# A change to a kernel

A Trainium2 kernel in Tile. Each change is traced through the code before it is run; then its result is given, and at the end why.

## The inputs

From the reference program:

~~~python
D_MODEL = 1024
BATCH = 1
SEQ = 512
DEPTH = 2
HEAD_DIM = 64
N_TOK_HEADS = 12
N_KV_HEADS = 3
GQA_GROUP = N_TOK_HEADS // N_KV_HEADS
N_MEM_HEADS = 4
N_MEM = 256
Q_W = N_TOK_HEADS * HEAD_DIM
KV_W = N_KV_HEADS * HEAD_DIM
QM_W = N_MEM_HEADS * HEAD_DIM
IN_W = Q_W + 2 * KV_W + QM_W
MIX_WIDTH = Q_W + QM_W
D_FF = -(-8 * D_MODEL // (3 * 256)) * 256
N_MIXERS = 3
BLOCK = 128
A_RADIUS = 128
C_GROUPS = ((128, 1), (512, 4), (2048, 16))
ROPE_THETA = 500000.0
ROPE_DIMS = HEAD_DIM // 4
AXIAL_THETA = 10000.0
GRID_W = 64
EPS = 1e-6
N_A = (DEPTH + 2) // N_MIXERS
N_B = (DEPTH + 1) // N_MIXERS
ATTN_SCALE = HEAD_DIM ** -0.5
kernel_name = 'hybrid_interleaved_window_axial_dilated_encoder'
_drawn_inputs = setup_inputs
def setup_inputs(seed: int = 0) -> dict:
    key = jax.random.key(seed)
    ks = jax.random.split(key, 14)
    nrm = jax.random.normal
    f32 = jnp.float32
    return {
        'x': nrm(ks[0], (BATCH, SEQ, D_MODEL), f32),
        'mem': nrm(ks[1], (BATCH, N_MEM, D_MODEL), f32),
        'mem_norm_g': 1.0 + 0.02 * nrm(ks[2], (D_MODEL,), f32),
        'w_in': nrm(ks[3], (DEPTH, D_MODEL, IN_W), f32) * D_MODEL ** -0.5,
        'w_mem_kv': nrm(ks[4], (DEPTH, D_MODEL, 2 * QM_W), f32) * D_MODEL ** -0.5,
        'w_o': nrm(ks[5], (DEPTH, MIX_WIDTH, D_MODEL), f32) * MIX_WIDTH ** -0.5,
        'g_mix_pre': 1.0 + 0.02 * nrm(ks[6], (DEPTH, D_MODEL), f32),
        'g_mix_post': 1.0 + 0.02 * nrm(ks[7], (DEPTH, D_MODEL), f32),
        'attn_sink': 0.5 * nrm(ks[8], (N_A, N_TOK_HEADS), f32),
        'qk_norm_g': 1.0 + 0.02 * nrm(ks[9], (N_B, 2, HEAD_DIM), f32),
        'w_gate_up': nrm(ks[10], (DEPTH, D_MODEL, 2 * D_FF), f32) * D_MODEL ** -0.5,
        'w_down': nrm(ks[11], (DEPTH, D_FF, D_MODEL), f32) * D_FF ** -0.5,
        'g_ffn_pre': 1.0 + 0.02 * nrm(ks[12], (DEPTH, D_MODEL), f32),
        'g_ffn_post': 1.0 + 0.02 * nrm(ks[13], (DEPTH, D_MODEL), f32),
    }
def setup_inputs(seed=0):
    import zlib
    import numpy as np
    out = dict(_drawn_inputs(seed))
    spreads = {}
    factors = {'mem_norm_g': 4.064,
     'attn_sink': 64.0,
     'qk_norm_g': 8.0,
     'g_ffn_pre': 2.764,
     'g_ffn_post': 3.769}
    for name, (base, spread) in spreads.items():
        noise = np.random.default_rng([zlib.crc32(name.encode()), seed]).standard_normal(out[name].shape)
        drawn = base * np.exp(spread * noise) if base else spread * noise
        out[name] = __import__('jax').numpy.asarray(drawn.astype(out[name].dtype))
    for name, factor in factors.items():
        out[name] = (out[name] * factor).astype(out[name].dtype)
    return out
~~~

## The kernel

This version passes the check below.

~~~python
from contextlib import ExitStack
import numpy as np
import concourse.bass as bass
from concourse import mybir
F32 = mybir.dt.float32
F32R = mybir.dt.float32r
AF = mybir.ActivationFunctionType
OP = mybir.AluOpType
AX = mybir.AxisListType
P = 128
S = 512
NT = S // P
D = 1024
KD = D // P
DEPTH = 2
NH = 12
NG = 3
NMH = 4
HD = 64
NMEM = 256
DFF = 2816
NF = DFF // P
EPS = 1e-6
NPART = 2
BIG = 1e37
PACE = [dict(lag=1.75, vlag=0.514, jstep=0.2, kstep=0.5, klag=0.9, qoff=0.0, qlag=0.9, late=2.1),
        dict(lag=1.75, vlag=0.52, jstep=0.2, kstep=0.322, klag=1.386, qoff=0.0, qlag=0.9, late=1.541)]
def _unit_layout(w, k0, nk, c0, nc_):
    v = w[k0 * P:(k0 + nk) * P, c0:c0 + nc_].reshape(nk, P, nc_)
    return v.transpose(1, 0, 2).reshape(P, nk * nc_)
def _pack(w_in, w_mem_kv, w_o, w_gate_up, w_down):
    wkv = np.empty((DEPTH, 4, P, 768), np.float32)
    wq = np.empty((DEPTH, 4, 2, P, 1024), np.float32)
    wm = np.empty((DEPTH, 4, P, 1024), np.float32)
    wo = np.empty((DEPTH, 2, KD // 2, P, 1024), np.float32)
    wgu = np.empty((DEPTH, NF, 2, P, 1024), np.float32)
    wd = np.empty((DEPTH, 2, NF // 2, P, 1024), np.float32)
    for l in range(DEPTH):
        for u in range(4):
            wkv[l, u] = _unit_layout(w_in[l], 2 * u, 2, 768, 384)
            wm[l, u] = _unit_layout(w_mem_kv[l], 2 * u, 2, 0, 512)
        for c in range(4):
            c0 = 256 * c if c < 3 else 1152
            for u in range(2):
                wq[l, c, u] = _unit_layout(w_in[l], 4 * u, 4, c0, 256)
        for h in range(2):
            for u in range(KD // 2):
                wo[l, h, u] = _unit_layout(w_o[l], 2 * u, 2, 512 * h, 512)
            for u in range(NF // 2):
                wd[l, h, u] = _unit_layout(w_down[l], 2 * u, 2, 512 * h, 512)
        for f in range(NF):
            for b in range(2):
                wgu[l, f, b] = _unit_layout(w_gate_up[l], 0, KD, b * DFF + f * P, P)
    return dict(wkv=wkv, wq=wq, wm=wm, wo=wo, wgu=wgu, wd=wd)
def _tables():
    ident = np.eye(P, dtype=np.float32)
    r = np.arange(P)[:, None]
    c = np.arange(P)[None, :]
    mask = np.zeros((P, 3 * P), np.float32)
    mask[:, :P] = np.where(c >= r, 0.0, BIG)
    mask[:, 2 * P:] = np.where(c <= r, 0.0, BIG)
    def tab(pos, n, theta):
        e = (np.arange(0, n, 2, dtype=np.float32) / np.float32(n)).astype(np.float64)
        inv = (np.float64(theta) ** -e).astype(np.float32)
        ang = (pos.astype(np.float32)[:, None] * inv[None, :]).astype(np.float64)
        return np.cos(ang).astype(np.float32), np.sin(ang).astype(np.float32)
    pos = np.arange(S)
    ca, sa = tab(pos, 16, 500000.0)
    cr, sr = tab(pos // 64, 32, 10000.0)
    cc, sc = tab(pos % 64, 32, 10000.0)
    ta = np.stack([np.concatenate([ca, ca], 1), np.concatenate([-sa, sa], 1)])
    tb = np.stack([np.concatenate([cr, cr, cc, cc], 1), np.concatenate([-sr, sr, -sc, sc], 1)])
    ta = ta.reshape(2, NT, P, 16).transpose(2, 0, 1, 3).reshape(P, -1)
    tb = tb.reshape(2, NT, P, 64).transpose(2, 0, 1, 3).reshape(P, -1)
    return dict(ident=ident, mask=mask, ropea=np.ascontiguousarray(ta), ropeb=np.ascontiguousarray(tb))
def _rows(ap, n):
    return bass.AP(tensor=ap.tensor, offset=ap.offset, ap=[[0, P], [1, n]])
class Trunk:
    def __init__(self, tc, a):
        self.tc, self.nc, self.a = tc, tc.nc, a
    def pool(self, stack, name, side="left", **kw):
        return stack.enter_context(self.tc.tile_pool(name=name, bufs=1, side=side, reuse_waits="tile", **kw))
    def psum(self, stack, name):
        return stack.enter_context(self.tc.tile_pool(name=name, bufs=1, space=bass.MemoryType.PSUM,
                                                      reuse_waits="tile"))
    def unit(self, src, dst=None, put=None, x=0, pool=None):
        nc, n = self.nc, src.shape[-1]
        def load():
            raw = self.wraw.tile([P, 1024], F32, tag="raw", name="raw", bufs=3)
            hi, lo = [(pool or self.whl).tile([P, 1024], F32R, tag=z, name=f"w{z}", bufs=4) for z in ("hi", "lo")]
            nc.sync.dma_start(raw[:, :n], src)
            return raw, hi, lo
        def part(t, c0, c1):
            raw, hi, lo = t
            self.split(hi[:, c0:c1], lo[:, c0:c1], raw[:, c0:c1])
        if put is None:
            t = load()
            part(t, 0, n)
            return t[1:]
        box = []
        def first():
            box.append(load())
            dst.append(box[0][1:])
            part(box[0], 0, n // NPART)
        put(x, first)
        for z in range(1, NPART):
            put(x + z / 4, lambda z=z: part(box[0], z * n // NPART, (z + 1) * n // NPART))
    def mm3(self, out, lh, ll, rh, rl, first, last):
        mm = self.nc.tensor.matmul
        mm(out, lh, rh, start=first, stop=False)
        mm(out, lh, rl, start=False, stop=False)
        mm(out, ll, rh, start=False, stop=last)
    def split(self, hi, lo, src):
        self.nc.scalar.activation(hi, src, AF.Copy)
        self.nc.vector.tensor_sub(lo, src, hi.bitcast(F32))
    def split_scaled(self, hi, lo, src, r):
        self.nc.scalar.activation(hi, src, AF.Copy, scale=r)
        self.nc.vector.scalar_tensor_tensor(lo, src, r, hi.bitcast(F32), op0=OP.mult, op1=OP.subtract)
    def rstd(self, r, ss, n):
        g = self.nc.gpsimd
        g.tensor_scalar(r, ss, 1.0 / n, EPS, op0=OP.mult, op1=OP.add)
        g.tensor_tensor(r, r, self.mhalf[:, :r.shape[1]], op=OP.pow)
    def squares(self, x, ss, scratch):
        self.nc.scalar.activation(scratch, x, AF.Square, accum_out=ss)
    def norm_pool(self, stack):
        self.npool = self.pool(stack, "norm", side="right")
    def gain(self, src, tag):
        g = self.npool.tile([P, D], F32, tag=tag, name="gain", bufs=1)
        self.nc.sync.dma_start(g, _rows(src, D))
        return g
    def pre_norm(self, xt, g, his, los, t, scratch, nq=4, rs=None):
        nc = self.nc
        h = self.hbuf.tile([P, D], F32, tag="h", name="h", bufs=1)
        ss = self.small.tile([P, 1], F32, tag="ss", name="ss", bufs=4)
        r = rs[:, t:t + 1] if rs is not None else self.small.tile([P, 1], F32, tag="r", name="r", bufs=4)
        self.squares(xt, ss, scratch)
        self.rstd(r, ss, D)
        if rs is not None:
            nc.vector.tensor_mul(h, xt, g)
        else:
            nc.vector.scalar_tensor_tensor(h, xt, r, g, op0=OP.mult, op1=OP.mult)
        def turn():
            for b in range(2):
                tp = self.tps.tile([P, 4, P], F32, tag="t", name="tp", bufs=2)
                for k in range(4):
                    nc.tensor.transpose(tp[:, k], h[:, (4 * b + k) * P:(4 * b + k + 1) * P], self.ident)
                k0 = 4 * b
                sl = (slice(None), slice(k0 % nq, k0 % nq + 4), slice(t * P, (t + 1) * P))
                self.split(his[k0 // nq][sl], los[k0 // nq][sl], tp)
        return turn
    def scale_rows(self, rs):
        self.rs = rs
        self.rq = self.small.tile([P, NT], F32, tag="rq", name="rq", bufs=2)
        self.nc.gpsimd.tensor_scalar(self.rq, rs, -(HD ** -0.5), 1.0, op0=OP.mult, op1=OP.mult)
    def new_rs(self):
        return self.small.tile([P, NT], F32, tag="rs", name="rs", bufs=3)
    def new_hT(self):
        self.hT = [[self.hp.tile([P, 4, S], F32R, tag=f"h{q}{z}", name="hT", bufs=1) for q in range(2)]
                   for z in range(2)]
        return self.hT
    def hslice(self, z, k, c0, c1):
        return self.hT[z][k // 4][:, k % 4, c0:c1]
    def mk_tiles(self, pool):
        return dict(a=pool.tile([P, NMH, NMEM], F32R, name="kma", tag="kma"),
                    b=pool.tile([P, NMH, NMEM], F32R, name="kmb", tag="kmb"),
                    v=pool.tile([P, 2, NMH, P], F32R, name="vm", tag="vm"))
    def mem_kv(self, l, mk, mT, rs, stage):
        w = []
        def prod(m, st):
            if not w:
                w.extend(self.unit(self.a["wm"][l, u]) for u in range(4))
            ps = self.aps.tile([P, 512], F32, tag="acc", name="ps", bufs=2)
            for k in range(KD):
                ms = (slice(None), k, slice(m * P, (m + 1) * P))
                c = slice((k % 2) * 512, (k % 2) * 512 + 512)
                self.mm3(ps, mT[0][ms], mT[1][ms], w[k // 2][0][:, c], w[k // 2][1][:, c], k == 0, k == KD - 1)
            kv = ps.rearrange("p (z h d) -> p z h d", z=2, d=HD)
            st["k2"] = stage.tile([P, 4, P], F32R, tag="q2", name="k2", bufs=2)
            r = rs[:, m:m + 1]
            self.split_scaled(st["k2"][:, :, :HD], st["k2"][:, :, HD:], kv[:, 0], r)
            self.split_scaled(mk["v"][:, m, :, :HD], mk["v"][:, m, :, HD:], kv[:, 1], r)
        out = []
        for m in range(2):
            st = {}
            out += [lambda m=m, st=st: prod(m, st),
                    lambda m=m, st=st: self.keys(st["k2"], mk["a"], mk["b"], m, 4)]
        return out
    def keys(self, k2, ka, kb, t, n):
        nc = self.nc
        tp = self.tps.tile([P, 4, P], F32, tag="t", name="tp", bufs=2)
        for h in range(n):
            nc.tensor.transpose(tp[:, h], k2[:, h].bitcast(F32), self.ident)
        c = slice(t * P, (t + 1) * P)
        nc.scalar.activation(ka[:, :, c], tp[:, :n], AF.Copy)
        nc.vector.tensor_copy(kb[:HD, :, c], tp[HD:, :n])
        nc.vector.tensor_copy(kb[HD:, :, c], tp[:HD, :n])
    def rope_a(self, x, t, n):
        v = self.nc.vector
        tmp = self.core.tile([P, 4, 16], F32, tag="rt", name="rt", bufs=2)
        cs, sn = self.ropet[:, 0, t], self.ropet[:, 1, t]
        v.tensor_mul(tmp[:, :n, 0:8], x[:, :n, 8:16], sn[:, None, 0:8].to_broadcast([P, n, 8]))
        v.tensor_mul(tmp[:, :n, 8:16], x[:, :n, 0:8], sn[:, None, 8:16].to_broadcast([P, n, 8]))
        v.tensor_mul(x[:, :n, 0:16], x[:, :n, 0:16], cs[:, None, :].to_broadcast([P, n, 16]))
        v.tensor_add(x[:, :n, 0:16], x[:, :n, 0:16], tmp[:, :n])
    def rope_b(self, x, t, n, z):
        nc = self.nc
        v = nc.vector
        tmp = self.core.tile([P, 4, HD], F32, tag="rt", name="rt", bufs=2)
        ss = self.small.tile([P, 4], F32, tag="ss4", name="ss4", bufs=2)
        nc.scalar.activation(tmp[:, :n], x[:, :n], AF.Square)
        v.tensor_reduce(ss[:, :n], tmp[:, :n], axis=AX.X, op=OP.add)
        r = self.small.tile([P, 4], F32, tag="r4", name="r4", bufs=2)
        self.rstd(r[:, :n], ss[:, :n], HD)
        v.tensor_mul(x[:, :n], x[:, :n], r[:, :n, None].to_broadcast([P, n, HD]))
        gc, gs = self.gt[:, z, 0, t], self.gt[:, z, 1, t]
        for b in range(2):
            for h in range(2):
                o = slice(32 * b + 16 * h, 32 * b + 16 * h + 16)
                i = slice(32 * b + 16 * (1 - h), 32 * b + 16 * (1 - h) + 16)
                v.tensor_mul(tmp[:, :n, o], x[:, :n, i], gs[:, None, o].to_broadcast([P, n, 16]))
        v.tensor_mul(x[:, :n], x[:, :n], gc[:, None, :].to_broadcast([P, n, HD]))
        v.tensor_add(x[:, :n], x[:, :n], tmp[:, :n])
    def rope(self, l, x, t, n, z):
        if l == 0:
            self.rope_a(x, t, n)
        else:
            self.rope_b(x, t, n, z)
    def kv_pieces(self, l):
        nc = self.nc
        self.ka = self.core.tile([P, NG, S], F32R, name="ka", tag="ka")
        self.kb = self.core.tile([P, NG, S], F32R, name="kb", tag="kb")
        self.vs = self.core.tile([P, NT, NG, P], F32R, name="vs", tag="vs")
        w = [self.unit(self.a["wkv"][l, u]) for u in range(4)]
        def prod(t, st, u):
            if u == 0:
                st["ps"] = self.aps.tile([P, 512], F32, tag="acc", name="ps", bufs=2)
            ps = st["ps"]
            for k in (2 * u, 2 * u + 1):
                c = slice((k % 2) * 384, (k % 2) * 384 + 384)
                self.mm3(ps[:, :384], self.hslice(0, k, t * P, t * P + P), self.hslice(1, k, t * P, t * P + P),
                         w[u][0][:, c], w[u][1][:, c], k == 0, k == KD - 1)
            if u == 3:
                kv = ps[:, :384].rearrange("p (z h d) -> p z h d", z=2, d=HD)
                r = self.rs[:, t:t + 1]
                self.split_scaled(self.vs[:, t, :, :HD], self.vs[:, t, :, HD:], kv[:, 1], r)
                kx = self.core.tile([P, 4, HD], F32, tag="qx", name="kx", bufs=3)
                nc.scalar.activation(kx[:, :NG], kv[:, 0], AF.Copy, scale=r)
                self.rope(l, kx, t, NG, 1)
                st["k2"] = self.core.tile([P, 4, P], F32R, tag="q2", name="k2", bufs=3)
                self.split(st["k2"][:, :NG, :HD], st["k2"][:, :NG, HD:], kx[:, :NG])
        out = []
        for t in range(NT):
            st = {}
            out.append(([lambda t=t, st=st, u=u: prod(t, st, u) for u in range(4)],
                        lambda t=t, st=st: self.keys(st["k2"], self.ka, self.kb, t, NG)))
        return out
    def q_pieces(self, l, c, qTs, put, x0):
        nc = self.nc
        w = []
        for z in range(2):
            self.unit(self.a["wq"][l, c, z], w, put, x0 - 1.5 + z / 2)
        def prod(t, st, u):
            if c not in qTs:
                qTs[c] = self.core.tile([P, 4, S], F32R, tag="qT", name="qT", bufs=2)
            if u == 0:
                st["ps"] = self.aps.tile([P, 512], F32, tag="acc", name="ps", bufs=2)
            ps = st["ps"]
            for k in (2 * u, 2 * u + 1):
                cs = slice((k % 4) * 256, (k % 4) * 256 + 256)
                self.mm3(ps[:, :256], self.hslice(0, k, t * P, t * P + P), self.hslice(1, k, t * P, t * P + P),
                         w[k // 4][0][:, cs], w[k // 4][1][:, cs], k == 0, k == KD - 1)
            if u == 3:
                qx = self.core.tile([P, 4, HD], F32, tag="qx", name="qx", bufs=3)
                q = ps[:, :256].rearrange("p (h d) -> p h d", d=HD)
                if l == 1 and c < 3:
                    nc.scalar.activation(qx, q, AF.Copy, scale=self.rs[:, t:t + 1])
                else:
                    nc.scalar.activation(qx, q, AF.Copy, scale=self.rq[:, t:t + 1])
                if c < 3:
                    self.rope(l, qx, t, 4, 0)
                st["q2"] = self.core.tile([P, 4, P], F32R, tag="q2", name="q2", bufs=3)
                self.split(st["q2"][:, :, :HD], st["q2"][:, :, HD:], qx)
        def stage(t, st):
            if c:
                tp = self.aps.tile([P, 4, P], F32, tag="acc", name="tp", bufs=2)
            else:
                tp = self.tps.tile([P, 4, P], F32, tag="t", name="tp", bufs=2)
            for h in range(4):
                nc.tensor.transpose(tp[:, h], st["q2"][:, h].bitcast(F32), self.ident)
            nc.scalar.activation(qTs[c][:, :, t * P:(t + 1) * P], tp, AF.Copy)
        out = []
        for t in range(NT):
            st = {}
            out.append(([lambda t=t, st=st, u=u: prod(t, st, u) for u in range(4)],
                        lambda t=t, st=st: stage(t, st)))
        return out
    def score(self, hd, i):
        nc = self.nc
        nk, sink = hd["nk"], hd["sink"]
        if i == 0:
            hd["rng"] = [(max(0, z - 1), min(NT, z + 2)) if sink is not None else (0, nk) for z in range(NT)]
            hd["nm"] = self.small.tile([P, 4], F32, tag="nm", name="nm", bufs=4)
            hd["den"] = self.small.tile([P, 4], F32, tag="den", name="den", bufs=4)
            hd["p"] = []
        nm, den = hd["nm"], hd["den"]
        k0, k1 = hd["rng"][i]
        n = (k1 - k0) * P
        s = self.aps.tile([P, 512], F32, tag="s", name="s", bufs=3)
        qi = hd["q"]()[:, i * P:(i + 1) * P]
        nc.tensor.matmul(s[:, :n], qi, hd["ka"][:, k0 * P:k1 * P], start=True, stop=False)
        nc.tensor.matmul(s[:, :n], qi, hd["kb"][:, k0 * P:k1 * P], start=False, stop=True)
        w = 3 * P if sink is not None else nk * P
        p = self.core.tile([P, w], F32, tag=f"p{nk}", name="p", bufs=self.pbufs[nk])
        src = s
        if sink is not None:
            off = (k0 - i + 1) * P
            nc.vector.tensor_tensor_reduce(p[:, :n], s[:, :n], self.mask[:, off:off + n], scale=1.0,
                                           scalar=self.nsink[:, sink:sink + 1], op0=OP.add, op1=OP.min,
                                           accum_out=nm[:, i:i + 1])
            src = p
        else:
            nc.vector.tensor_reduce(nm[:, i:i + 1], s[:, :n], axis=AX.X, op=OP.min)
        nc.scalar.activation(p[:, :n], src[:, :n], AF.Exp, bias=nm[:, i:i + 1], scale=-1.0,
                             accum_out=den[:, i:i + 1])
        hd["p"].append(p)
        if i < NT - 1:
            return
        rd = self.small.tile([P, 4], F32, tag="rd", name="rd", bufs=4)
        if sink is not None:
            es = self.small.tile([P, 4], F32, tag="es", name="es", bufs=3)
            nc.scalar.activation(es, nm, AF.Exp, bias=self.sink[:, sink:sink + 1], scale=1.0)
            nc.vector.tensor_add(den, den, es)
        nc.vector.reciprocal(rd, den)
        for z, (k0, k1) in enumerate(hd["rng"]):
            n = (k1 - k0) * P
            self.pooled = nc.gpsimd.tensor_scalar(hd["p"][z][:, :n], hd["p"][z][:, :n], rd[:, z:z + 1], 1.0,
                                                  op0=OP.mult, op1=OP.mult)
    def turn(self, hd, j):
        nc = self.nc
        qs = [i for i in range(NT) if hd["rng"][i][0] <= j < hd["rng"][i][1]]
        m = len(qs)
        tp = self.tps.tile([P, 4, P], F32, tag="t", name="tp", bufs=2)
        for z, i in enumerate(qs):
            jj = j - hd["rng"][i][0]
            nc.tensor.transpose(tp[:, z], hd["p"][i][:, jj * P:(jj + 1) * P], self.ident)
        th = self.core.tile([P, 4, P], F32R, tag="th", name="th", bufs=4)
        tl = self.core.tile([P, 4, P], F32R, tag="tl", name="tl", bufs=4)
        self.split(th[:, :m], tl[:, :m], tp[:, :m])
        hd[j] = (qs[0] * P, (qs[-1] + 1) * P, th[:, :m].rearrange("p a b -> p (a b)"),
                 tl[:, :m].rearrange("p a b -> p (a b)"))
    def value(self, hd, j):
        nc = self.nc
        if j == 0:
            hd["o"] = self.aps.tile([P, S], F32, tag="pv", name="o", bufs=1)
        o, hg = hd["o"], hd["hg"]
        c0, c1, th, tl = hd[j]
        last = j == hd["nk"] - 1
        nc.tensor.matmul(o[:, c0:c1], hd["v"][j], th, start=(j == 0), stop=False, skip_group_check=True)
        nc.tensor.matmul(o[:, c0:c1], hd["v"][j], tl, start=False, stop=last, skip_group_check=True)
        if not last:
            return
        odd = hg % 2
        here = slice(HD, P) if odd else slice(0, HD)
        there = slice(0, HD) if odd else slice(HD, P)
        tmp = self.core.tile([P, S], F32, tag="tmp", name="tmp", bufs=2)
        nc.scalar.activation(tmp[here], o[there], AF.Copy)
        nc.vector.tensor_add(self.tok[here, hg // 2], o[here], tmp[here])
    def consts(self, glob, tmp):
        nc, a = self.nc, self.a
        self.ropet = glob.tile([P, 2, NT, 16], F32, name="ropet")
        nc.gpsimd.dma_start(self.ropet.rearrange("p a t d -> p (a t d)"), a["ropea"])
        self.sink = glob.tile([P, NH], F32, name="sink")
        self.nsink = glob.tile([P, NH], F32, name="nsink")
        nc.gpsimd.dma_start(self.sink, _rows(a["attn_sink"], NH))
        nc.gpsimd.tensor_scalar(self.nsink, self.sink, -1.0, 1.0, op0=OP.mult, op1=OP.mult)
        rt = tmp.tile([P, 2, NT, HD], F32, name="ropeb")
        nc.gpsimd.dma_start(rt.rearrange("p a t d -> p (a t d)"), a["ropeb"])
        g = tmp.tile([P, 2, HD], F32, name="qkg")
        nc.gpsimd.dma_start(g.rearrange("p z d -> p (z d)"), _rows(a["qk_norm_g"], 2 * HD))
        nc.gpsimd.tensor_scalar(g[:, 0], g[:, 0], -(HD ** -0.5), 1.0, op0=OP.mult, op1=OP.mult)
        self.gt = glob.tile([P, 2, 2, NT, HD], F32, name="gt")
        for z in range(2):
            nc.gpsimd.tensor_mul(self.gt[:, z, 0], rt[:, 0], g[:, z, None, :].to_broadcast([P, NT, HD]))
            for b in range(2):
                for h in range(2):
                    o = slice(32 * b + 16 * h, 32 * b + 16 * h + 16)
                    i = slice(32 * b + 16 * (1 - h), 32 * b + 16 * (1 - h) + 16)
                    nc.gpsimd.tensor_mul(self.gt[:, z, 1, :, o], rt[:, 1, :, o],
                                         g[:, z, None, i].to_broadcast([P, NT, 16]))
    def mixer(self, l, mk, late):
        nc = self.nc
        pc = PACE[l]
        if l == 0:
            self.mask = self.core.tile([P, 3 * P], F32, name="mask", tag="mask")
            nc.gpsimd.dma_start(self.mask, self.a["mask"])
        self.pbufs = {4: 12 if l == 0 else 10, 2: 6}
        qT, items = {}, []
        def put(x, f):
            items.append((x, len(items), f))
        def lay(tiles, x0, dx, lag):
            for t, (prods, last) in enumerate(tiles):
                for u, f in enumerate(prods):
                    put(x0 + (t + u / len(prods)) * dx, f)
                put(x0 + (t + 1) * dx + lag, last)
        def heads():
            for hg in range(NH + NMH):
                c, h = divmod(hg, 4)
                hd = dict(hg=hg, q=lambda c=c, h=h: qT[c][:, h], sink=hg if l == 0 and c < 3 else None)
                if c < 3:
                    hd.update(nk=NT, ka=self.ka[:, c], kb=self.kb[:, c], v=[self.vs[:, j, c] for j in range(NT)])
                else:
                    hd.update(nk=2, ka=mk["a"][:, h], kb=mk["b"][:, h], v=[mk["v"][:, j, h] for j in range(2)])
                for i in range(NT):
                    put(hg + i / 4, lambda hd=hd, i=i: self.score(hd, i))
                for j in range(hd["nk"]):
                    x = hg + pc["lag"] + j * (pc["jstep"] if c < 3 else 2 * pc["jstep"])
                    put(x, lambda hd=hd, j=j: self.turn(hd, j))
                    put(x + pc["vlag"], lambda hd=hd, j=j: self.value(hd, j))
        if True:
            def reload():
                with self.tc.issue_after(self.pooled.ins):
                    for z in "abv":
                        nc.gpsimd.dma_start(mk[z], self.spill[z])
            for z, f in enumerate(late):
                put(-8 * pc["kstep"] - 1 + (pc["late"] + z) * pc["kstep"], f)
            lay(self.kv_pieces(l), -8 * pc["kstep"] - 1, pc["kstep"], pc["klag"])
            lay(self.q_pieces(l, 0, qT, put, -4 * pc["kstep"] - 1), -4 * pc["kstep"] - 1, pc["kstep"], pc["klag"])
            for c in range(1, 4):
                x0 = 4 * c - 5 + pc["qoff"]
                lay(self.q_pieces(l, c, qT, put, x0), x0, 1, pc["qlag"])
            if l:
                put(1, reload)
            heads()
            for _, _, f in sorted(items, key=lambda z: z[:2]):
                f()
    def post_norm(self, t, o, y, ss, g, gn, resid, dst, rs):
        nc = self.nc
        xt = self.npool.tile([P, D], F32, tag="x", name="xt", bufs=2)
        nc.sync.dma_start(xt, resid[t])
        r = self.small.tile([P, 1], F32, tag="ro", name="ro", bufs=4)
        nc.gpsimd.tensor_tensor(r, ss[:, 0:1], ss[:, 1:2], op=OP.add)
        self.rstd(r, r, D)
        for h in range(2):
            c = slice(512 * h, 512 * h + 512)
            nc.vector.scalar_tensor_tensor(y[:, c], o[h], r, g[:, c], op0=OP.mult, op1=OP.mult)
        nc.vector.tensor_add(y, y, xt)
        nc.sync.dma_start(dst[t], y)
        if gn is not None:
            return self.pre_norm(y, gn, self.hT[0], self.hT[1], t, xt, rs=rs)
    def new_y(self):
        return self.npool.tile([P, D], F32, tag="y", name="y", bufs=2)
    def prod(self, ps, get, nk, k, t, wu):
        c = slice((k % 2) * 512, (k % 2) * 512 + 512)
        self.mm3(ps, get(0, k, t), get(1, k, t), wu[0][:, c], wu[1][:, c], k == 0, k == nk - 1)
    def mix_out(self, get, w, wpool, gpost, gpre, resid, dst):
        g, gn = self.gain(gpost, "gpost"), self.gain(gpre, "gpre")
        wu = [[self.unit(w[h, u], pool=wpool if h else None) for u in range(4)] for h in range(2)]
        self.new_hT()
        late = []
        for t in range(NT):
            ps = [self.mps.tile([P, 512], F32, tag="mm", name="ps", bufs=6) for _ in range(2)]
            ss = self.small.tile([P, 2], F32, tag="ss2", name="ss2", bufs=4)
            y = self.new_y()
            for h in range(2):
                for k in range(KD):
                    self.prod(ps[h], get, KD, k, t, wu[h][k // 2])
                self.squares(ps[h], ss[:, h:h + 1], y[:, 512 * h:512 * h + 512])
            late.append(self.post_norm(t, ps, y, ss, g, gn, resid, dst, None))
            if t:
                late.pop(0)()
        return late
    def ffn_out(self, get, w, gpost, gpre, resid, dst, rs):
        nc = self.nc
        g = self.gain(gpost, "gpost")
        gn = self.gain(gpre, "gpre") if gpre is not None else None
        o0 = [self.npool.tile([P, 512], F32, tag=f"o{t}", name="o0", bufs=1) for t in range(NT)]
        ss = self.small.tile([P, NT, 2], F32, tag="sso", name="sso", bufs=2)
        nu = NF // 2
        for h in range(2):
            ps = [self.mps.tile([P, 512], F32, tag="mm", name="ps", bufs=6) for _ in range(NT)]
            tail = nu - 4 if h else nu
            for u in range(tail):
                wu = self.unit(w[h, u])
                for t in range(NT):
                    for k in (2 * u, 2 * u + 1):
                        self.prod(ps[t], get, NF, k, t, wu)
            if h == 0:
                for t in range(NT):
                    nc.vector.tensor_copy(o0[t], ps[t])
                    self.squares(ps[t], ss[:, t, 0:1], self.new_y()[:, :512])
        wu = [self.unit(w[1, u]) for u in range(tail, nu)]
        if gn is not None:
            self.new_hT()
        late = []
        for t in range(NT):
            for k in range(2 * tail, NF):
                self.prod(ps[t], get, NF, k, t, wu[k // 2 - tail])
            y = self.new_y()
            self.squares(ps[t], ss[:, t, 1:2], y[:, 512:])
            late.append(self.post_norm(t, [o0[t], ps[t]], y, ss[:, t], g, gn, resid, dst, rs))
            if gn is not None and t:
                late.pop(0)()
        if rs is not None:
            self.scale_rows(rs)
        return late
    def ffn(self, l, fpool, late):
        nc = self.nc
        F = [[fpool.tile([P, 2, S], F32R, tag=f"f{q}{z}", name="f", bufs=1) for q in range(NF // 2)]
             for z in range(2)]
        w = {}
        def gate_up(f, c0, c1, pg):
            for b in range(2):
                for k in range(KD):
                    s = slice(k * P, (k + 1) * P)
                    self.mm3(pg[b][:, c0:c1], w[f][b][0][:, s], w[f][b][1][:, s], self.hslice(0, k, c0, c1),
                             self.hslice(1, k, c0, c1), k == 0, k == KD - 1)
        def act(f, c0, c1, pg):
            sl = self.npool.tile([P, D], F32, tag="y", name="sl", bufs=2)
            nc.scalar.activation(sl[:, c0:c1], pg[0][:, c0:c1], AF.Silu)
            nc.vector.tensor_mul(sl[:, c0:c1], sl[:, c0:c1], pg[1][:, c0:c1])
            self.split(F[0][f // 2][:, f % 2, c0:c1], F[1][f // 2][:, f % 2, c0:c1], sl[:, c0:c1])
        def banks():
            return [self.mps.tile([P, 512], F32, tag="mm", name="pg", bufs=6) for _ in range(2)]
        def units(f):
            w[f] = [self.unit(self.a["wgu"][l, f, b]) for b in range(2)]
        pgs = []
        for f in range(2):
            units(f)
            pgs.append(banks())
            gate_up(f, 0, 256, pgs[f])
        for z in late:
            z()
        for f in range(2):
            gate_up(f, 256, 512, pgs[f])
            act(f, 0, 512, pgs[f])
        for f in range(2, NF):
            units(f)
            pg = banks()
            gate_up(f, 0, 512, pg)
            act(f, 0, 512, pg)
        return lambda z, k, t: F[z][k // 2][:, k % 2, t * P:(t + 1) * P]
    def start(self, mk, tokp):
        nc, a = self.nc, self.a
        with ExitStack() as st:
            tmp = self.pool(st, "memtmp")
            mT = [tmp.tile([P, KD, NMEM], F32R, name=f"mT{z}") for z in range(2)]
            mk1 = self.mk_tiles(tmp)
            gm = self.gain(a["mem_norm_g"], "gpost")
            g0 = self.gain(a["g_mix_pre"][0], "gpre")
            rm, rs = self.new_rs(), self.new_rs()
            for m in range(2):
                xt = self.npool.tile([P, D], F32, tag="x", name="xt", bufs=2)
                nc.sync.dma_start(xt, a["mem"][0, m * P:(m + 1) * P])
                self.pre_norm(xt, gm, [mT[0]], [mT[1]], m, tmp.tile([P, D], F32, tag="scr", name="scr", bufs=2), nq=KD, rs=rm)()
            self.new_hT()
            steps = self.mem_kv(0, mk, mT, rm, tmp) + self.mem_kv(1, mk1, mT, rm, tmp)
            xs = []
            for t in range(NT):
                steps[2 * t]()
                xt = self.npool.tile([P, D], F32, tag="y", name="xt", bufs=2)
                nc.sync.dma_start(xt, a["x"][0, t * P:(t + 1) * P])
                xs.append(self.pre_norm(xt, g0, self.hT[0], self.hT[1], t, tmp.tile([P, D], F32, tag="scr", name="scr", bufs=2), rs=rs))
                if t:
                    steps[2 * t - 1]()
                    xs.pop(0)()
            self.scale_rows(rs)
            steps[-1]()
            self.consts(self.glob, tmp)
            for z in "abv":
                nc.gpsimd.dma_start(self.spill[z], mk1[z])
        return xs
    def run(self):
        tc, nc, a = self.tc, self.nc, self.a
        with ExitStack() as top:
            top.enter_context(tc.manual_schedule(engines={mybir.EngineType.PE}))
            glob = self.glob = self.pool(top, "glob")
            self.small = self.pool(top, "small")
            self.wraw = self.pool(top, "wraw")
            self.whl = self.pool(top, "whl")
            self.hp = self.pool(top, "hT")
            self.hbuf = self.pool(top, "h")
            self.tps = self.psum(top, "tps")
            dram = top.enter_context(tc.tile_pool(name="dram", bufs=1, space=bass.MemoryType.DRAM))
            xs = [[dram.tile([P, D], F32, name=f"x{i}{t}", tag=f"x{i}{t}") for t in range(NT)] for i in range(3)]
            self.spill = dict(a=dram.tile([P, NMH, NMEM], F32R, name="ska", tag="ska"),
                              b=dram.tile([P, NMH, NMEM], F32R, name="skb", tag="skb"),
                              v=dram.tile([P, 2, NMH, P], F32R, name="svm", tag="svm"))
            x0 = [a["x"][0, t * P:(t + 1) * P] for t in range(NT)]
            out = [a["out"][0, t * P:(t + 1) * P] for t in range(NT)]
            self.ident = glob.tile([P, P], F32, name="ident")
            nc.sync.dma_start(self.ident, a["ident"])
            self.mhalf = glob.tile([P, 4], F32, name="mhalf")
            nc.gpsimd.memset(self.mhalf, -0.5)
            norm = ExitStack()
            self.norm_pool(norm)
            late = []
            for l in range(DEPTH):
                mix = ExitStack()
                tokp = self.pool(mix, f"tok{l}")
                core = ExitStack()
                self.aps = self.psum(core, f"aps{l}")
                mkp = self.pool(core, f"mk{l}")
                mk = self.mk_tiles(mkp)
                if l == 0:
                    late = self.start(mk, tokp)
                norm.close()
                self.core = self.pool(core, f"core{l}")
                self.tok = tokp.tile([P, KD, S], F32, name="tok")
                self.mixer(l, mk, late)
                core.close()
                norm = ExitStack()
                self.norm_pool(norm)
                post = ExitStack()
                self.mps = self.psum(post, f"mps{l}")
                thp = self.pool(mix, f"tokhl{l}")
                tok = [[thp.tile([P, S], F32R, name=f"tok{k}{z}") for k in range(KD)] for z in range(2)]
                for k in range(KD):
                    self.split(tok[0][k], tok[1][k], self.tok[:, k])
                wop = self.pool(mix, f"wo{l}")
                late = self.mix_out(lambda z, k, t: tok[z][k][:, t * P:(t + 1) * P], a["wo"][l], wop,
                                    a["g_mix_post"][l], a["g_ffn_pre"][l], x0 if l == 0 else xs[1], xs[2 * l])
                mix.close()
                ff = ExitStack()
                fpool = self.pool(ff, f"f{l}")
                get = self.ffn(l, fpool, late)
                last = l == DEPTH - 1
                late = self.ffn_out(get, a["wd"][l], a["g_ffn_post"][l], None if last else a["g_mix_pre"][l + 1],
                                    xs[2 * l], out if last else xs[1], None if last else self.new_rs())
                ff.close()
                post.close()
            norm.close()
def kernel(x, mem, mem_norm_g, w_in, w_mem_kv, w_o, g_mix_pre, g_mix_post, attn_sink,
           qk_norm_g, w_gate_up, w_down, g_ffn_pre, g_ffn_post):
    import concourse.bacc as _bacc
    import concourse.tile as _tile
    from concourse.bass_utils import run_bass_kernel_spmd as _run
    arr = lambda v: np.ascontiguousarray(np.asarray(v))
    ins = dict(x=x, mem=mem, mem_norm_g=mem_norm_g, g_mix_pre=g_mix_pre, g_mix_post=g_mix_post,
               attn_sink=attn_sink, qk_norm_g=qk_norm_g, g_ffn_pre=g_ffn_pre, g_ffn_post=g_ffn_post)
    ins = {k: arr(v) for k, v in ins.items()}
    ins.update(_pack(*[arr(v) for v in (w_in, w_mem_kv, w_o, w_gate_up, w_down)]))
    ins.update(_tables())
    nc = _bacc.Bacc("TRN2", target_bir_lowering=False, num_devices=1)
    arrays, aps = {}, {}
    for name, v in ins.items():
        arrays[f"in_{name}_dram"] = v
        aps[name] = nc.dram_tensor(f"in_{name}_dram", v.shape, mybir.dt.from_np(v.dtype), kind="ExternalInput").ap()
    aps["out"] = nc.dram_tensor("out_0_dram", (1, S, D), F32, kind="ExternalOutput").ap()
    with _tile.TileContext(nc, schedule_with_timeline_sim=True) as tc:
        Trunk(tc, aps).run()
    r = _run(nc, [arrays], core_ids=[0])
    return r.results[0]["out_0_dram"]
~~~

## The check

Each version is built for the chip and then run in the instruction-level simulator with its race detector on. The run must end, and the outputs must be finite and agree with the reference within bounds. A version can fail by a data race, a semaphore race, a deadlock, NaN or inf, wrong values, a read of memory that it has not written, or a refusal by the build. The simulator fills memory that was never written with NaN and refuses most reads of bytes that still belong to an earlier tile. Tile gives a tile its slot at its first write; tiles of one tag take their slots in the order in which the code first writes them, while other ready work may be reordered; a deadlock over slots is found when the kernel is built. The race detector takes semaphore waits and drains, with what follows from them, as order. Queue order serves between TensorE's matmuls and transposes, except in the row-tile case below; on another engine it does not order a compute instruction's write after an earlier compute instruction's read, whatever the distance. It also counts as data races, when nothing orders them, two engines on one PSUM bank and 32-partition quadrant, reads included; two matmuls from different row tiles of one tiling mode into one bank and quadrant; and two Pool instructions in which different Q7 cores both read or both write the same 16 partitions, the cores being counted from each operand's start partition. A wait on an engine's compute instruction covers its earlier compute instructions. Most reads of SBUF or PSUM bytes last written under another tensor's name are refused, padding included.

## Change 1, to the kernel above

~~~diff
--- before.py
+++ after.py
@@ -23,8 +23,8 @@
 EPS = 1e-6
 NPART = 2
 BIG = 1e37
-PACE = [dict(lag=1.75, vlag=0.514, jstep=0.2, kstep=0.5, klag=0.9, qoff=0.0, qlag=0.9, late=2.1),
-        dict(lag=1.75, vlag=0.52, jstep=0.2, kstep=0.322, klag=1.386, qoff=0.0, qlag=0.9, late=1.541)]
+PACE = [dict(lag=1.6, vlag=0.514, jstep=0.25, kstep=0.5, klag=0.9, qoff=0.0, qlag=.9, late=2.1),
+ dict(lag=1.6, vlag=0.52, jstep=0.25, kstep=0.322, klag=1.386, qoff=0.0, qlag=.9, late=1.541)]
 def _unit_layout(w, k0, nk, c0, nc_):
     v = w[k0 * P:(k0 + nk) * P, c0:c0 + nc_].reshape(nk, P, nc_)
     return v.transpose(1, 0, 2).reshape(P, nk * nc_)
~~~

### Trace

1. One hunk, two lines of `PACE`. For both layers `lag` goes from 1.75 to 1.6 and `jstep` from 0.2 to 0.25; `qlag=.9` is the same number and the remaining keys keep their values. Only `heads()` reads these two, for the sort keys of `turn` and `value`. Tags touched by the new order: PSUM `t` (2), `pv` (1), indirectly `s` (3); SBUF `p4`, `p2`, `th`, `tl`, `tmp`. No shape or operand changes.

2. Keys per head. Scores stay at `hg + i/4`: 0, 0.25, 0.5, 0.75. Token turns move from 1.75, 1.95, 2.15, 2.35 to 1.6, 1.85, 2.1, 2.35. Layer 0 values become 2.114, 2.364, 2.614, 2.864; layer 1 adds 0.006. Memory heads step by `2 * pc["jstep"]` = 0.5: turns 1.6 and 2.1 (were 1.75 and 2.15), values 2.114 and 2.614.

3. Does any `turn` run before its inputs are named? `hd["rng"]` is set at key 0 and `hd["p"]` is complete at 0.75, where the `gpsimd.tensor_scalar` calls are also traced. The earliest turn is 1.6, so the transposes read the scaled tiles. Each `hd[j]` is set 0.514 or 0.52 before `value` reads it.

4. Does `pv`, with one buffer, get overlapped? Head 0 ends at 2.864 and head 1 opens at 3.114. Middle: head 7 ends at 9.864, head 8 opens at 10.114. Token to memory: head 11 ends at 13.864, head 12 opens at 14.114. Memory: 12 ends at 14.614, 13 opens at 15.114; head 15 ends at 17.614. The gap falls from 0.4 to 0.25 between token heads but the order holds, so the next allocation waits only on an ACT copy and a Vector add traced earlier.

5. Could the accumulation in that bank be disturbed? The values still run j = 0, 1, 2, 3 inside one head. `start=(j == 0)` clears bits in its bank; the Trainium skill's PSUM page says columns whose bit is clear are overwritten and the others added to. In layer 0, j=0 covers columns 0:256 and j=1 covers 0:384, so 256:384 is overwritten first and summed later. The group order is unaltered.

6. `th`/`tl`, four buffers each. Turns now come evenly every 0.25 (2.35, then 2.6 for the next head). A turn's buffer lives 0.514 or 0.52, so three are live at most; the fifth turn is 1.0 later, after the value that frees its slot. The `t` banks then always drain, because each split depends only on earlier PE work. Other `t` users end sooner: the chunk 0 stages finish at -0.1 (layer 0) and 0.386 (layer 1).

7. `p4` with 10 buffers in layer 1. Heads 0 and 1 take eight, head 2 takes two at 2.0 and 2.25. Its third, at 2.5, needs head 0's first tile, last read by the turn at 2.35. That last key is unchanged: 1.6 + 0.75 equals 1.75 + 0.6. Layer 0 has 12, which is looser.

8. `p2` with 6 buffers: is there a cycle through `s`? Head 12 takes four, head 13 takes two at 13.0 and 13.25. Scores 13.5, 13.75 and 14.0 have matmuls queued whose Exp must wait for head 12's last turn, at 14.1. They fill all three `s` slots; the fourth score is at 14.25, after 14.1. PE therefore reaches the freeing turn. Next trip: 14.5, 14.75 and 15.0 are stalled, the turn is at 15.1, the next score at 15.25. Last trip: 15.5 and 15.75 stall until 16.1. The turns between (13.6 for head 12, 14.6 for head 13) read tiles whose slots were already available. No cycle.

9. Projections: do moved turns block `acc` or `qT`? Chunk 2 stages fill `qT[2]` at 4.9 to 7.9, after head 3's last score at 3.75 frees `qT[0]`. Neither the scores nor the projections moved, and turns do not use `acc`. `reload` at key 1 still follows the head 0 score that sets `self.pooled`.

10. Forecast: the tightest place is the `p2`/`s` chain, closed by the last turn at `hg + 2.1` sitting before the score at `hg + 2.25`. All dependencies are still traced producer first, with no new operand, so a pass is expected with the same arithmetic.

Verdict before the run: it passes the check (chance of passing: 93 in 100).

### Result

The version passed the check.

## Why change 1 passed

A near version deadlocked:

~~~text
DeadlockException: Deadlock detected!
Tile raw_2661 (needed by I-2664, InstDMACopy from kernel.py::91) is waiting for a slot of tag 'raw' (without tag= or offset=, a tile's tag is its name) of pool 'wraw' (bufs=3); all of that tag's slots are held by raw_2643, raw_2649, raw_2655.
Tile p_2366 (needed by I-2368, InstActivation from kernel.py::323) is waiting for a slot of tag 'p2' of pool 'core0' (bufs=6); all of that tag's slots are held by p_2259, p_2278, p_2292, p_2310, p_2333, p_2352.
[cut]
~~~

From that version to this one:

~~~diff
--- before.py
+++ after.py
@@ -24,6 +24,6 @@
 NPART = 2
 BIG = 1e37
-PACE = [dict(lag=2.0, vlag=0.514, jstep=0.2, kstep=0.5, klag=0.9, qoff=0.0, qlag=.9, late=2.1),
- dict(lag=2.0, vlag=0.52, jstep=0.2, kstep=0.322, klag=1.386, qoff=0.0, qlag=.9, late=1.541)]
+PACE = [dict(lag=1.6, vlag=0.514, jstep=0.25, kstep=0.5, klag=0.9, qoff=0.0, qlag=.9, late=2.1),
+ dict(lag=1.6, vlag=0.52, jstep=0.25, kstep=0.322, klag=1.386, qoff=0.0, qlag=.9, late=1.541)]
 def _unit_layout(w, k0, nk, c0, nc_):
     v = w[k0 * P:(k0 + nk) * P, c0:c0 + nc_].reshape(nk, P, nc_)
~~~

The riskiest place is tag `p2`: six tiles, four per memory head. Head 12 takes four and head 13 two (13.0, 13.25). The Exps of 13.5, 13.75 and 14.0 then need a slot from head 12, freed only after its last turn has read it. Their score matmuls already fill the three `s` buffers (`tag="s"`, `bufs=3`), so TensorE, whose order `manual_schedule` keeps as written, must reach that turn before the fourth score at 14.25. The turn is at 12 + `lag` + 2*`jstep` = 12 + 1.6 + 0.5 = 14.1, so it does. Heads 13 and 14 repeat it: 15.1 before 15.25, and 16.1 behind only 15.5 and 15.75.

In the near version `lag=2.0, jstep=0.2` put it at 14.4, behind 14.25: the score waits for `s`, the Exp for `p2`, the slot for the turn. The message shows the Exp's part of this in `core0`: an InstActivation waits for `p2`, six tiles held; the wait for `s` is not in the printed lines. They are likely head 12's four and head 13's two; the `raw` wait is likely downstream. The rule comes from the code's order and buffer counts; the message confirms its `p2` wait, and the pass with the turn at 14.1 agrees.

In the near version token heads escape: in layer 0, with 12 buffers, the last turn at 2.6 precedes head 3's first score at 3.0.

The trace in hindsight. Step 8 decided it. It counted six `p2` tiles against four per head, named 13.5, 13.75 and 14.0 as the stalled scores, and compared the fourth score, 14.25, with the turn at 14.1. Recounted, 12 + 1.6 + 0.5 = 14.1; the previous kernel had 12 + 1.75 + 0.4 = 14.15, so the margin grew from 0.10 to 0.15. Step 7's 2.35 against 2.5 for layer 1's `p4` is right, as are step 4's gaps of 0.4 and 0.25. The result settles the slot doubts of steps 4, 6, 7, 8 and 9 for the build, and the simulator run agrees; a chip run is not run.

To carry over. When a change moves sort keys that interleave producers and consumers on an engine whose order is kept, check for each tag that the turn freeing a slot comes before the first score that finds no free `s` buffer, the memory heads with their own step and pool size included.
